# A change to a kernel

A Trainium2 kernel in Tile. Each change is traced through the code before it is run; then its result is given, and at the end why.

## The inputs

From the reference program:

~~~python
D_MODEL = 1024
BATCH = 1
SEQ = 512
DEPTH = 1
MIX_WIDTH = D_MODEL
POOL_WIDTH = MIX_WIDTH // 2
POOL_WINDOWS = (2, 4, 8, 16)
POOL_GROUPS = len(POOL_WINDOWS)
POOL_CH = POOL_WIDTH // POOL_GROUPS
ATTN_WIDTH = MIX_WIDTH - POOL_WIDTH
HEAD_DIM = 64
ATTN_HEADS = ATTN_WIDTH // HEAD_DIM
IN_COLS = POOL_WIDTH + 3 * ATTN_WIDTH
BLOCK = 256
TOP_K_BLOCKS = 3
QCHUNK = 64
NUM_BUCKETS = 32
MAX_DISTANCE = 1024
D_FF = 4 * D_MODEL
PLE_DIM = 256
EPS = 1e-6
NEG = -1e30
kernel_name = "hybrid_pool_moba_layer"
_first_inputs = setup_inputs
_drawn_inputs = setup_inputs
def setup_inputs(seed: int = 0) -> dict:
    key = jax.random.key(seed)
    ks = jax.random.split(key, 16)
    f32 = jnp.float32
    nrm = lambda k, shape, fan: jax.random.normal(k, shape, f32) * (fan ** -0.5)
    gain = lambda k: 1.0 + 0.02 * jax.random.normal(k, (DEPTH, D_MODEL), f32)
    return {
        "x": jax.random.normal(ks[0], (BATCH, SEQ, D_MODEL), f32),
        "p": jax.random.normal(ks[1], (DEPTH, BATCH, SEQ, PLE_DIM), f32),
        "w_in": nrm(ks[2], (DEPTH, D_MODEL, IN_COLS), D_MODEL),
        "w_pool": nrm(ks[3], (DEPTH, POOL_GROUPS, POOL_CH, POOL_CH), POOL_CH),
        "pool_scale": 1.0 + 0.02 * jax.random.normal(ks[4], (DEPTH, POOL_WIDTH), f32),
        "w_out": nrm(ks[5], (DEPTH, MIX_WIDTH, D_MODEL), MIX_WIDTH),
        "rel_bias": 0.5 * jax.random.normal(ks[6], (NUM_BUCKETS, ATTN_HEADS), f32),
        "g_mix_pre": gain(ks[7]),
        "g_mix_post": gain(ks[8]),
        "g_mlp_pre": gain(ks[9]),
        "g_mlp_post": gain(ks[10]),
        "w_up": nrm(ks[11], (DEPTH, D_MODEL, D_FF), D_MODEL),
        "w_down": nrm(ks[12], (DEPTH, D_FF, D_MODEL), D_FF),
        "w_ple_proj": nrm(ks[13], (DEPTH, PLE_DIM, D_MODEL), PLE_DIM),
        "w_ple_gate": nrm(ks[14], (DEPTH, D_MODEL, D_MODEL), D_MODEL),
    }
def setup_inputs(seed=0):
    import zlib
    import numpy as np
    out = dict(_first_inputs(seed))
    spreads = {}
    factors = {'pool_scale': 4.091,
     'g_mix_pre': 3.852,
     'g_mix_post': 4.154,
     'g_mlp_pre': 4.442,
     'g_mlp_post': 5.272}
    for name, (base, spread) in spreads.items():
        noise = np.random.default_rng([zlib.crc32(name.encode()), seed]).standard_normal(out[name].shape)
        drawn = base * np.exp(spread * noise) if base else spread * noise
        out[name] = __import__('jax').numpy.asarray(drawn.astype(out[name].dtype))
    for name, factor in factors.items():
        out[name] = (out[name] * factor).astype(out[name].dtype)
    return out
def setup_inputs(seed=0):
    import zlib
    import numpy as np
    out = dict(_drawn_inputs(seed))
    spreads = {}
    factors = {'pool_scale': 2.805,
     'g_mix_post': 7.561,
     'g_mlp_pre': 24.722,
     'g_mlp_post': 41.384,
     'rel_bias': 4.977,
     'w_ple_gate': 21.648,
     'p': 5.963,
     'w_ple_proj': 5.944}
    for name, (base, spread) in spreads.items():
        noise = np.random.default_rng([zlib.crc32(name.encode()), seed]).standard_normal(out[name].shape)
        drawn = base * np.exp(spread * noise) if base else spread * noise
        out[name] = __import__('jax').numpy.asarray(drawn.astype(out[name].dtype))
    for name, factor in factors.items():
        out[name] = (out[name] * factor).astype(out[name].dtype)
    return out
~~~

## The kernel

This version passes the check below.

~~~python
import math
from contextlib import ExitStack
import concourse.bass as bass
import concourse.tile as tile
from concourse import mybir
from concourse.masks import make_identity
from concourse._compat import with_exitstack
F32 = mybir.dt.float32
F32R = mybir.dt.float32r
AF = mybir.ActivationFunctionType
ALU = mybir.AluOpType
P = 128
NB = 32
MAX_DIST = 1024
EPS = 1e-6
NEG = -1e30
BIG = 3.0e38
UD = 1024
RAW = 3
SLOTS = 4
MORE = 2
NCH = 4
AHEAD = 5
def bucket_starts(n):
    exact = NB // 2
    starts = list(range(exact))
    for i in range(NB - exact):
        starts.append(math.ceil(exact * (MAX_DIST / exact) ** (i / (NB - exact)) - 1e-9))
    return [s for s in starts if s < n]
@with_exitstack
def hybrid_layer(ctx: ExitStack, tc: tile.TileContext, x, p, w_in, w_pool, pool_scale, w_out,
                 rel_bias, g_mix_pre, g_mix_post, g_mlp_pre, g_mlp_post, w_up, w_down,
                 w_ple_proj, w_ple_gate, out):
    nc = tc.nc
    S, D = x.shape[1], x.shape[2]
    H = rel_bias.shape[1]
    FF = w_up.shape[2]
    PW = pool_scale.shape[1]
    AW = D - PW
    DH = AW // H
    NT, ND = S // P, D // P
    NG = w_pool.shape[1]
    PLE = p.shape[3]
    NPK = PLE // P
    HALF = D // 2
    FC = FF // NCH // P
    LO, HI = slice(0, HALF), slice(HALF, D)
    x2, p2, out2 = x[0], p[0, 0], out[0]
    w_in, w_pool, w_out = w_in[0], w_pool[0], w_out[0]
    w_up, w_down = w_up[0], w_down[0]
    w_ple_proj, w_ple_gate = w_ple_proj[0], w_ple_gate[0]
    const = ctx.enter_context(tc.tile_pool(name="const", bufs=1))
    small = ctx.enter_context(tc.tile_pool(name="small", bufs=8))
    wts = ctx.enter_context(tc.tile_pool(name="wts", bufs=1))
    act = ctx.enter_context(tc.tile_pool(name="act", bufs=1))
    ps = ctx.enter_context(tc.tile_pool(name="ps", bufs=1, space=bass.MemoryType.PSUM))
    def psum(tag, bufs, shape=(P, 512)):
        return ps.tile(list(shape), F32, tag=tag, bufs=bufs, name=f"ps_{tag}")
    def one():
        return psum("one", 3)
    def four():
        return psum("four", 3)
    def f32(ap):
        return ap.bitcast(F32)
    units, groups, loaded = [], {}, {}
    def rows(group, w, k0, nk, c0, cols, order=None):
        per = UD // cols
        for k in order or range(0, nk, per):
            src = w[(k0 + k) * P:(k0 + k + per) * P, c0:c0 + cols]
            groups.setdefault(group, []).append(len(units))
            units.append((src.rearrange("(k q) c -> q k c", q=P), per, k))
    qc, kc, vc = PW, PW + AW, PW + 2 * AW
    rows("e0", w_ple_proj, 0, NPK, 0, 512)
    rows("v", w_in, 0, ND, vc, 512)
    fill = [["q1", "k1<"], ["k1>", "p3"], ["q2", "k2<"], ["k2>", "p2"], ["q3", "k3<"],
            ["k3>", "p1"], ["p0"], []]
    for name in ["q0", "k0"] + [n for n in sum(fill, []) if n[-1] != ">"]:
        base = {"q": qc, "k": kc, "p": 0}[name[0]]
        rows(name[:2], w_in, 0, ND, base + int(name[1]) * P, P)
    for hf in range(2):
        rows(f"o{hf}", w_out, 0, ND, hf * HALF, 512, (2, 4, 0, 6))
    rows("e1", w_ple_proj, 0, NPK, HALF, 512)
    for c in range(NCH):
        for f in range(FC):
            rows(f"u{c}_{f}", w_up, 0, ND, (c * FC + f) * P, P)
        for hf in range(2):
            rows(f"d{c}_{hf}", w_down, c * FC, FC, hf * HALF, 512)
    for hf in range(2):
        rows(f"s{hf}", w_ple_gate, 0, ND, hf * HALF, 512)
    by_pool = set(range(1, groups["u0_0"][0] + AHEAD + 3)) - set(groups["v"][1::2])
    def split(dst_hi, dst_lo, src, lo=None):
        nc.scalar.copy(dst_hi, src)
        return (lo or nc.vector).tensor_tensor(dst_lo, src, f32(dst_hi), op=ALU.subtract)
    free = [(wts, s) for s in range(SLOTS)]
    nxt, landed, made = [0], {}, {}
    def load():
        while free and nxt[0] < len(units):
            i = nxt[0]
            nxt[0] += 1
            pool, s = free.pop(0)
            src, n, _ = units[i]
            raw = wts.tile([P, UD], F32, tag="raw", bufs=RAW, name="raw")
            hi = pool.tile([P, UD], F32R, tag=f"wh{s}", bufs=1, name=f"wh{s}")
            lo = pool.tile([P, UD], F32R, tag=f"wl{s}", bufs=1, name=f"wl{s}")
            raw_k = raw.rearrange("q (k c) -> q k c", k=n)
            parts = 1 if i else n
            for part in range(parts):
                k = slice(part * n // parts, (part + 1) * n // parts)
                landed[i] = nc.sync.dma_start(raw_k[:, k, :], src[:, k, :]).ins
            for part in range(parts):
                c = slice(part * UD // parts, (part + 1) * UD // parts)
                made[i] = split(hi[:, c], lo[:, c], raw[:, c],
                                nc.gpsimd if i in by_pool else nc.vector).ins
            loaded[i] = [t.rearrange("q (k c) -> q k c", k=n) for t in (hi, lo)] + [(pool, s)]
    def done(u):
        free.append(loaded.pop(u)[2])
        load()
    def three(o, sh, sl, mh, ml, start, stop):
        nc.tensor.matmul(o, sh, mh, start=start, stop=False)
        nc.tensor.matmul(o, sh, ml, start=False, stop=False)
        nc.tensor.matmul(o, sl, mh, start=False, stop=stop)
    def features(group, ah, al, o, c=slice(0, None), last=True):
        (u,) = groups[group]
        wh, wl, _ = loaded[u]
        for k in range(ND):
            three(o, wh[:, k, :], wl[:, k, :], ah[:, k, c], al[:, k, c], k == 0, k == ND - 1)
        if last:
            done(u)
    def tokens(group, ah, al, ts, os, last, c=slice(0, None)):
        us = groups[group]
        for u in us:
            wh, wl, _ = loaded[u]
            _, n, k = units[u]
            for t, o in zip(ts, os):
                col = slice(t * P, (t + 1) * P)
                for j in range(n):
                    three(o, ah[:, k + j, col], al[:, k + j, col], wh[:, j, c], wl[:, j, c],
                          u == us[0] and j == 0, u == us[-1] and j == n - 1)
            if last:
                done(u)
    ident = const.tile([P, P], F32, name="ident")
    make_identity(nc, ident)
    eps = const.tile([P, 1], F32, name="eps")
    nc.vector.memset(eps, EPS)
    def table(f, after):
        t = small.tile([P, 1], F32, tag="table", bufs=2, name="table")
        nc.scalar.activation(t, after, f)
    def spread(pool, g, name):
        t = pool.tile([P, D], F32, name=name)
        src = bass.AP(tensor=g.tensor, offset=g.offset, ap=[[0, P], [1, D]])
        nc.sync.dma_start(t, src)
        return t
    isd = 1.0 / math.sqrt(D)
    def mean_square(acc, src, junk):
        nc.scalar.activation(junk, src, AF.Square, scale=isd, accum_out=acc)
    def rstd(ms, more):
        s = small.tile([P, 1], F32, name="rs_s")
        nc.scalar.activation(s, ms, AF.Sqrt, bias=more)
        v = small.tile([P, 1], F32, name="rs_v")
        nc.vector.tensor_add(v, ms, more)
        r = small.tile([P, 1], F32, name="rs_r")
        nc.vector.reciprocal(r, s)
        e = small.tile([P, 1], F32, name="rs_e")
        nc.vector.scalar_tensor_tensor(e, r, v, r, op0=ALU.mult, op1=ALU.mult)
        nc.vector.tensor_scalar(e, e, -0.5, 1.5, op0=ALU.mult, op1=ALU.add)
        o = small.tile([P, 1], F32, name="rs_o")
        nc.vector.tensor_mul(o, r, e)
        return o
    def to_features(src, dst_h, dst_l, t, b0, b1):
        for b in range(b0, b1, 4):
            tp = psum("tp", 2, (P, 4, P))
            for k in range(4):
                turned = nc.tensor.transpose(
                    tp[:, k, :], src[:, (b - b0 + k) * P:(b - b0 + k + 1) * P], ident)
            c = slice(t * P, (t + 1) * P)
            split(dst_h[:, b:b + 4, c], dst_l[:, b:b + 4, c], tp)
        return turned.ins
    keep = ctx.enter_context(tc.tile_pool(name="keep", bufs=1))
    pp = [keep.tile([P, NT, HALF], F32, name="pp0")]
    pT_h = keep.tile([P, NPK, S], F32R, name="pT_h")
    pT_l = keep.tile([P, NPK, S], F32R, name="pT_l")
    aT_h = act.tile([P, ND, S], F32R, tag="aTh", name="aT_h")
    aT_l = act.tile([P, ND, S], F32R, tag="aTl", name="aT_l")
    xt = x2.rearrange("(t q) d -> t q d", q=P)
    ypool = tc.alloc_tile_pool(name="ypool", bufs=1, side="right", reuse_waits="tile")
    Yh = ypool.tile([P, ND, S], F32R, name="Yh")
    Yl = ypool.tile([P, ND, S], F32R, name="Yl")
    begin = tc.alloc_tile_pool(name="begin", bufs=1, side="right", reuse_waits="tile")
    p_sb = begin.tile([P, NT, PLE], F32, name="p_sb")
    for k in range(NPK):
        c = slice(k * P, (k + 1) * P)
        nc.sync.dma_start(p_sb[:, :, c], p2[:, c].rearrange("(t q) c -> q t c", q=P))
    table(AF.Sqrt, eps)
    xs = [begin.tile([P, D], F32, name=f"x{t}") for t in range(NT)]
    held = free[1:]
    del free[1:]
    load()
    nc.sync.dma_start(xs[0], xt[0])
    gpre = spread(begin, g_mix_pre, "gpre")
    for k in range(NPK):
        tp = psum("tp", 2, (P, 4, P))
        for t in range(NT):
            nc.tensor.transpose(tp[:, t, :], p_sb[:, t, k * P:(k + 1) * P], ident)
        split(pT_h[:, k, :], pT_l[:, k, :], tp.rearrange("q t c -> q (t c)"))
    nc.sync.dma_start(xs[1], xt[1])
    free.extend(held)
    load()
    with tc.issue_after(landed[groups["v"][2]]):
        for t in range(2, NT):
            nc.sync.dma_start(xs[t], xt[t])
    for t in range(NT):
        ms = small.tile([P, 1], F32, name="ms")
        an = begin.tile([P, D], F32, tag="an", bufs=2, name="an")
        mean_square(ms, xs[t], an)
        r = rstd(ms, eps)
        for hf in range(2):
            c = slice(hf * HALF, (hf + 1) * HALF)
            nc.vector.scalar_tensor_tensor(an[:, c], xs[t][:, c], r, gpre[:, c],
                                           op0=ALU.mult, op1=ALU.mult)
            to_features(an[:, c], aT_h, aT_l, t, 4 * hf, 4 * hf + 4)
    def embed(hf, bank, ts):
        for t in ts:
            o = bank()
            tokens(f"e{hf}", pT_h, pT_l, [t], [o], t == NT - 1)
            (nc.scalar.copy if hf else nc.vector.tensor_copy)(pp[hf][:, t, :], o)
    embed(0, four, range(NT))
    table(AF.Exp, r)
    begin.release()
    with (tc.tile_pool(name="att", bufs=1, side="right", reuse_waits="tile") as att,
          tc.tile_pool(name="heads", bufs=1, side="right", reuse_waits="tile") as heads):
        vs = att.tile([P, NT, H, 2, DH], F32R, name="vs")
        for t in range(NT):
            o = four()
            tokens("v", aT_h, aT_l, [t], [o], t == NT - 1)
            split(vs[:, t, :, 0, :], vs[:, t, :, 1, :], o.rearrange("q (h d) -> q h d", h=H))
        W = S + P
        tab = const.tile([H, NB], F32, name="tab")
        nc.sync.dma_start(tab, rel_bias.rearrange("b h -> h b"))
        line = heads.tile([H, W], F32, name="line")
        starts = bucket_starts(S)
        with tc.issue_after(made[groups["v"][2]]):
            for b, s0 in enumerate(starts):
                e = starts[b + 1] if b + 1 < len(starts) else S
                nc.gpsimd.tensor_copy(line[:, S - e:S - s0], tab[:, b:b + 1].to_broadcast([H, e - s0]))
            nc.gpsimd.memset(line[:, S:], NEG)
        lines = []
        for h in range(0, H, 2):
            rep = tc.dram_tile([2, P, W], F32, name=f"lines{h}")
            nc.sync.dma_start(rep, line[h:h + 2, None, :].to_broadcast([2, P, W]))
            lines.append(rep)
        def bias_tile(h):
            t = heads.tile([P, S], F32, tag="T", bufs=2, name="T")
            rep = lines[h // 2]
            off = rep.offset + (h % 2) * P * W + P - 1
            nc.sync.dma_start(t, bass.AP(tensor=rep.tensor, offset=off, ap=[[W - 1, P], [1, S]]))
            return t
        prow = const.tile([NG, P], F32, name="prow")
        nc.sync.dma_start(prow, pool_scale[0].rearrange("(g c) -> g c", c=P))
        wp = att.tile([P, NG, P], F32, tag="S3", bufs=2, name="wp")
        nc.sync.dma_start(wp, w_pool.rearrange("g c d -> c g d"))
        wph = heads.tile([P, NG, P], F32R, name="wph")
        wpl = heads.tile([P, NG, P], F32R, name="wpl")
        split(wph, wpl, wp)
        psc = const.tile([P, NG], F32, name="psc")
        tpp = psum("tp", 2)
        nc.tensor.transpose(tpp[:, :NG], prow, ident[:NG, :NG])
        nc.vector.tensor_copy(psc, tpp[:, :NG])
        PAD = 16
        cnt = const.tile([P, PAD], F32, name="cnt")
        nc.gpsimd.iota(cnt, pattern=[[1, PAD]], base=1, channel_multiplier=0,
                       allow_small_or_imprecise_dtypes=True)
        rc = const.tile([P, PAD], F32, name="rc")
        nc.vector.reciprocal(rc, cnt)
        def pool_group(g):
            w = 2 << g
            o = one()
            features(f"p{g}", aT_h, aT_l, o)
            u = heads.tile([P, PAD + S], F32, tag="pu", bufs=1, name="pu")
            nc.gpsimd.memset(u[:, :PAD], 0.0)
            nc.scalar.copy(u[:, PAD:], o)
            cur, s = u, 1
            while s < w:
                nxt = heads.tile([P, PAD + S], F32, tag="pw", bufs=2, name="pw")
                nc.gpsimd.memset(nxt[:, :PAD], 0.0)
                nc.gpsimd.tensor_tensor(nxt[:, PAD:], cur[:, PAD:], cur[:, PAD - s:PAD - s + S],
                                        op=ALU.add)
                cur, s = nxt, 2 * s
            m = w - 1
            e = small.tile([P, PAD], F32, name="edge", bufs=2)
            nc.vector.tensor_mul(e[:, :m], cur[:, PAD:PAD + m], rc[:, :m])
            nc.vector.tensor_sub(e[:, :m], e[:, :m], u[:, PAD:PAD + m])
            d = u[:, PAD:]
            nc.vector.scalar_tensor_tensor(d, cur[:, PAD:], 1.0 / w, d, op0=ALU.mult,
                                           op1=ALU.subtract)
            nc.vector.tensor_copy(d[:, :m], e[:, :m])
            dh = heads.tile([P, S], F32R, tag="dh", bufs=1, name="dh")
            dl = heads.tile([P, S], F32R, tag="dl", bufs=1, name="dl")
            split(dh, dl, d)
            return g, dh, dl
        def pool_out(g, dh, dl):
            o = one()
            three(o, wph[:, g, :], wpl[:, g, :], dh, dl, True, True)
            nc.scalar.activation(Yh[:, g, :], o, AF.Copy, scale=psc[:, g:g + 1])
            nc.vector.scalar_tensor_tensor(Yl[:, g, :], o, psc[:, g:g + 1], f32(Yh[:, g, :]),
                                           op0=ALU.mult, op1=ALU.subtract)
        scale = DH ** -0.5
        half = [slice(0, DH), slice(DH, P)]
        qs, ks, kl = {}, {}, {}
        begun = {}
        def project(name):
            j, part, name = int(name[1]), name[2:], name[:2]
            o = begun.pop(name) if part == ">" else one()
            if part == "<":
                begun[name] = o
                features(name, aT_h, aT_l, o[:, :S // 2], slice(0, S // 2), False)
                return
            c = slice(S // 2 if part else 0, S)
            features(name, aT_h, aT_l, o[:, c], c)
            if name[0] == "q":
                for i in range(2):
                    a, b = half[i], half[1 - i]
                    t = heads.tile([P, S], F32R, tag="qs", bufs=3, name="qs")
                    nc.scalar.activation(t[a], o[a], AF.Copy, scale=scale)
                    nc.vector.scalar_tensor_tensor(t[b], o[a], scale, f32(t[a]), op0=ALU.mult,
                                                   op1=ALU.subtract)
                    qs[2 * j + i] = t
            else:
                lo = heads.tile([P, S], F32R, tag="kl", bufs=2, name="kl")
                for i in range(2):
                    a, b = half[i], half[1 - i]
                    t = heads.tile([P, S], F32R, tag="ks", bufs=3, name="ks")
                    split(t[a], lo[a], o[a])
                    nc.scalar.copy(t[b], o[a])
                    ks[2 * j + i] = t
                kl[j] = lo
        def scores(h, T):
            r = half[h % 2]
            q, k, lo = qs[h], ks[h], kl[h // 2]
            probs = []
            for t in range(NT):
                w = (t + 1) * P
                wide = max(w, 2 * P)
                c = slice(t * P, (t + 1) * P)
                o = four()
                nc.tensor.matmul(o[:, :wide], q[:, c], k[:, :wide], start=True, stop=False)
                nc.tensor.matmul(o[:, :wide], q[r, c], lo[r, :wide], start=False, stop=True)
                st = small.tile([P, 4], F32, name="st", bufs=10)
                a = att.tile([P, w], F32, tag=f"S{t}", bufs=2, name="a")
                lag = S - w
                nc.vector.tensor_tensor_reduce(a, o[:, :w], T[:, lag:lag + w], -1.0, BIG,
                                               ALU.add, ALU.min, st[:, 0:1])
                nc.scalar.activation(a, a, AF.Exp, bias=st[:, 0:1], scale=-1.0,
                                     accum_out=st[:, 1:2])
                nc.vector.reciprocal(st[:, 2:3], st[:, 1:2])
                nc.vector.tensor_scalar(a, a, st[:, 2:3], None, op0=ALU.mult)
                probs.append(a)
            return probs
        STEP = S - P
        LEN = STEP * (NT - 1) + S
        def turn(probs):
            ph = att.tile([P, LEN], F32R, tag="ph", bufs=1, name="ph")
            pl = att.tile([P, LEN], F32R, tag="pl", bufs=1, name="pl")
            z = slice(STEP * (NT - 1) + S - 2 * P, STEP * (NT - 1) + S - P)
            nc.gpsimd.memset(f32(ph[:, z]), 0.0)
            nc.gpsimd.memset(f32(pl[:, z]), 0.0)
            for t in range(NT):
                tp = psum("tp", 2, (P, 4, P))
                for k in range(t + 1):
                    nc.tensor.transpose(tp[:, k, :], probs[t][:, k * P:(k + 1) * P], ident)
                dst = [bass.AP(tensor=a.tensor, offset=a.offset + t * P,
                               ap=[list(a.ap[0]), [STEP, t + 1], [1, P]]) for a in (ph, pl)]
                split(*dst, tp[:, :t + 1, :])
            return ph, pl
        pair = []
        def values(h, ph, pl):
            o = one()
            for k in range(NT):
                q0 = min(k * P, S - 2 * P)
                v = vs[:, k, h, :, :].rearrange("q a d -> q (a d)")
                c = slice(STEP * k + q0, STEP * k + S)
                nc.tensor.matmul(o[:, q0:], v, ph[:, c], start=k == 0, stop=False)
                nc.tensor.matmul(o[:, q0:], v, pl[:, c], start=False, stop=k == NT - 1)
            r, j = half[h % 2], NG + h // 2
            if h % 2 == 0:
                pair[:] = [att.tile([P, S], F32, tag="y", bufs=1, name="y")]
            y = pair[0]
            nc.scalar.copy(y[r], o[half[1]])
            nc.vector.tensor_add(y[r], y[r], o[half[0]])
            if h % 2:
                split(Yh[:, j, :], Yl[:, j, :], y)
        project("q0")
        project("k0")
        pend, pooled = None, []
        T = bias_tile(0)
        for h in range(H):
            probs = scores(h, T)
            if h + 1 < H:
                T = bias_tile(h + 1)
            before = len(pooled)
            for name in fill[h]:
                if name[0] == "p":
                    pooled.append(pool_group(int(name[1])))
                else:
                    project(name)
            if pend is not None:
                values(*pend)
            pend = (h, *turn(probs))
            for _ in range(before):
                pool_out(*pooled.pop(0))
        values(*pend)
    wmore = ctx.enter_context(tc.tile_pool(name="wmore", bufs=1, reuse_waits="tile"))
    free.extend((wmore, SLOTS + s) for s in range(MORE))
    load()
    mlp = ctx.enter_context(tc.tile_pool(name="mlp", bufs=1, reuse_waits="tile"))
    mid = tc.alloc_tile_pool(name="mid", bufs=1, reuse_waits="tile")
    h_sb = mlp.tile([P, NT, D], F32, name="h_sb")
    pp.append(mlp.tile([P, NT, HALF], F32, name="pp1"))
    gpost, gmlp = spread(mid, g_mix_post, "gpost"), spread(mid, g_mlp_pre, "gmlp")
    for t in range(NT):
        nc.sync.dma_start(h_sb[:, t, :], xt[t])
    table(AF.Sqrt, probs[NT - 1][:, 0:1])
    def junk(n):
        return mlp.tile([P, n], F32, tag="rq", bufs=4, name="junk")
    ts = list(range(NT))
    ms0 = [small.tile([P, 1], F32, name="ms0") for _ in ts]
    mg = [mid.tile([P, D], F32, name=f"mg{t}") for t in ts]
    os = [four(), four(), four(), one()]
    tokens("o0", Yh, Yl, ts, os, True)
    for t in ts:
        mean_square(ms0[t], os[t], junk(HALF))
        nc.vector.tensor_scalar(ms0[t], ms0[t], EPS, None, op0=ALU.add)
        nc.vector.tensor_mul(mg[t][:, LO], os[t], gpost[:, LO])
    mT_h = act.tile([P, ND, S], F32R, tag="aTh", name="mT_h")
    mT_l = act.tile([P, ND, S], F32R, tag="aTl", name="mT_l")
    for t in ts:
        o = four() if t else one()
        tokens("o1", Yh, Yl, [t], [o], t == NT - 1)
        with tc.high_priority():
            ms = small.tile([P, 1], F32, name="ms")
            mean_square(ms, o, junk(HALF))
            m, h = mg[t], h_sb[:, t, :]
            nc.vector.tensor_mul(m[:, HI], o, gpost[:, HI])
            r = rstd(ms, ms0[t])
            nc.vector.scalar_tensor_tensor(h, m, r, h, op0=ALU.mult, op1=ALU.add)
            ms = small.tile([P, 1], F32, name="ms")
            mean_square(ms, h, m)
            r = rstd(ms, eps)
            for hf in range(2):
                c = slice(hf * HALF, (hf + 1) * HALF)
                nc.vector.scalar_tensor_tensor(m[:, c], h[:, c], r, gmlp[:, c], op0=ALU.mult,
                                               op1=ALU.mult)
                turned = to_features(m[:, c], mT_h, mT_l, t, 4 * hf, 4 * hf + 4)
        if t == 1:
            first_half = turned
    embed(1, one, ts[:2])
    with tc.issue_after(first_half):
        embed(1, one, ts[2:])
    mid.release()
    ypool.release()
    late = ctx.enter_context(tc.tile_pool(name="late", bufs=1, side="right", reuse_waits="tile"))
    end = ctx.enter_context(tc.tile_pool(name="end", bufs=1, reuse_waits="tile"))
    facc = end.tile([P, NT, D], F32, name="facc")
    gfin = spread(end, g_mlp_post, "gfin")
    fs = [small.tile([P, 2], F32, name="fs") for _ in ts]
    def up(c, f, fh, fl, cols=slice(0, S), last=True):
        n = cols.stop - cols.start
        o = one()[:, :n]
        features(f"u{c}_{f}", mT_h, mT_l, o, cols, last)
        r = mlp.tile([P, n], F32, tag="rq", bufs=4, name="r")
        q = mlp.tile([P, n], F32, tag="rq", bufs=4, name="q")
        nc.scalar.activation(r, o, AF.Relu)
        nc.vector.tensor_mul(q, r, r)
        split(fh[:, f, cols], fl[:, f, cols], q)
    for c in range(NCH):
        if c == 1:
            table(AF.Sigmoid, facc[:, 0, 0:1])
        fh = late.tile([P, FC, S], F32R, tag="fh", bufs=1, name="fh")
        fl = late.tile([P, FC, S], F32R, tag="fl", bufs=1, name="fl")
        ahead = AHEAD if c == 0 else 0
        for f in range(ahead):
            up(c, f, fh, fl, slice(0, S // 2), False)
        for f in range(FC):
            up(c, f, fh, fl, slice(S // 2 if f < ahead else 0, S))
        for hf in range(2):
            cc = slice(hf * HALF, (hf + 1) * HALF)
            if c < NCH - 1:
                os = [four(), four(), four(), one()]
                tokens(f"d{c}_{hf}", fh, fl, ts, os, True)
                for t in ts:
                    if c == 0:
                        nc.scalar.copy(facc[:, t, cc], os[t])
                    else:
                        nc.vector.tensor_add(facc[:, t, cc], facc[:, t, cc], os[t])
                continue
            if hf == 0:
                hT_h = act.tile([P, ND, S], F32R, tag="aTh", name="hT_h")
                hT_l = act.tile([P, ND, S], F32R, tag="aTl", name="hT_l")
            for t in ts:
                o = four()
                tokens(f"d{c}_{hf}", fh, fl, [t], [o], t == NT - 1)
                with tc.high_priority():
                    d, h = facc[:, t, :], h_sb[:, t, :]
                    nc.vector.tensor_add(d[:, cc], d[:, cc], o)
                    mean_square(fs[t][:, hf:hf + 1], d[:, cc], junk(HALF))
                    nc.vector.tensor_mul(d[:, cc], d[:, cc], gfin[:, cc])
                    if hf == 0:
                        nc.vector.tensor_scalar(fs[t][:, 0:1], fs[t][:, 0:1], EPS, None, op0=ALU.add)
                        continue
                    r = rstd(fs[t][:, 1:2], fs[t][:, 0:1])
                    for b in range(2):
                        bb = slice(b * HALF, (b + 1) * HALF)
                        nc.vector.scalar_tensor_tensor(h[:, bb], d[:, bb], r, h[:, bb],
                                                       op0=ALU.mult, op1=ALU.add)
                        to_features(h[:, bb], hT_h, hT_l, t, 4 * b, 4 * b + 4)
    ot = out2.rearrange("(t q) d -> t q d", q=P)
    for hf in range(2):
        for t in ts:
            tail = hf == 1 and t == NT - 1
            for c0, n in ((0, HALF // 2), (HALF // 2, HALF // 2)) if tail else ((0, HALF),):
                cc = slice(hf * HALF + c0, hf * HALF + c0 + n)
                o = four()[:, :n]
                tokens(f"s{hf}", hT_h, hT_l, [t], [o], t == NT - 1 and c0 + n == HALF,
                       slice(c0, c0 + n))
                g = mlp.tile([P, n], F32, tag="rq", bufs=4, name="g")
                nc.scalar.activation(g, o, AF.Sigmoid)
                nc.vector.tensor_mul(g, g, pp[hf][:, t, c0:c0 + n])
                nc.vector.tensor_add(g, g, h_sb[:, t, cc])
                nc.sync.dma_start(ot[t][:, cc], g)
_INS = ['x', 'p', 'w_in', 'w_pool', 'pool_scale', 'w_out', 'rel_bias', 'g_mix_pre', 'g_mix_post',
        'g_mlp_pre', 'g_mlp_post', 'w_up', 'w_down', 'w_ple_proj', 'w_ple_gate']
_OUTS = [((1, 512, 1024), 'float32')]
def kernel(**inputs):
    import numpy as _np
    import concourse.bacc as _bacc
    import concourse.tile as _tile
    from concourse import mybir as _mybir
    from concourse.bass_utils import run_bass_kernel_spmd as _run
    nc = _bacc.Bacc("TRN2", target_bir_lowering=False, num_devices=1)
    arrays, args = {}, []
    for name in _INS:
        a = _np.ascontiguousarray(inputs[name])
        arrays[f"in_{name}_dram"] = a
        args.append(nc.dram_tensor(f"in_{name}_dram", a.shape, _mybir.dt.from_np(a.dtype), kind="ExternalInput").ap())
    for i, (shape, dtype) in enumerate(_OUTS):
        dt = _mybir.dt.from_np(_np.dtype(dtype))
        args.append(nc.dram_tensor(f"out_{i}_dram", shape, dt, kind="ExternalOutput").ap())
    with _tile.TileContext(nc, schedule_with_timeline_sim=True) as tc:
        hybrid_layer(tc, *args)
    r = _run(nc, [arrays], core_ids=[0])
    got = tuple(r.results[0][f"out_{i}_dram"] for i in range(len(_OUTS)))
    return got[0]
~~~

## The check

Each version is built for the chip and then run in the instruction-level simulator with its race detector on. The run must end, and the outputs must be finite and agree with the reference within bounds. A version can fail by a data race, a semaphore race, a deadlock, NaN or inf, wrong values, a read of memory that it has not written, or a refusal by the build. The simulator fills memory that was never written with NaN and refuses most reads of bytes that still belong to an earlier tile. Tile gives a tile its slot at its first write; tiles of one tag take their slots in the order in which the code first writes them, while other ready work may be reordered; a deadlock over slots is found when the kernel is built. The race detector takes semaphore waits and drains, with what follows from them, as order. Queue order serves between TensorE's matmuls and transposes, except in the row-tile case below; on another engine it does not order a compute instruction's write after an earlier compute instruction's read, whatever the distance. It also counts as data races, when nothing orders them, two engines on one PSUM bank and 32-partition quadrant, reads included; two matmuls from different row tiles of one tiling mode into one bank and quadrant; and two Pool instructions in which different Q7 cores both read or both write the same 16 partitions, the cores being counted from each operand's start partition. A wait on an engine's compute instruction covers its earlier compute instructions. Most reads of SBUF or PSUM bytes last written under another tensor's name are refused, padding included.

## Change 1, to the kernel above

~~~diff
--- before.py
+++ after.py
@@ -243,16 +243,12 @@
                 e = starts[b + 1] if b + 1 < len(starts) else S
                 nc.gpsimd.tensor_copy(line[:, S - e:S - s0], tab[:, b:b + 1].to_broadcast([H, e - s0]))
             nc.gpsimd.memset(line[:, S:], NEG)
-        lines = []
-        for h in range(0, H, 2):
-            rep = tc.dram_tile([2, P, W], F32, name=f"lines{h}")
-            nc.sync.dma_start(rep, line[h:h + 2, None, :].to_broadcast([2, P, W]))
-            lines.append(rep)
+        lines = tc.dram_tile([H, W], F32, name="lines")
+        nc.sync.dma_start(lines, line)
         def bias_tile(h):
             t = heads.tile([P, S], F32, tag="T", bufs=2, name="T")
-            rep = lines[h // 2]
-            off = rep.offset + (h % 2) * P * W + P - 1
-            nc.sync.dma_start(t, bass.AP(tensor=rep.tensor, offset=off, ap=[[W - 1, P], [1, S]]))
+            off = lines.offset + h * W + P - 1
+            nc.sync.dma_start(t, bass.AP(tensor=lines.tensor, offset=off, ap=[[-1, P], [1, S]]))
             return t
         prow = const.tile([NG, P], F32, name="prow")
         nc.sync.dma_start(prow, pool_scale[0].rearrange("(g c) -> g c", c=P))
~~~

### Trace

1. The diff has one hunk. It removes the list `lines` of four DRAM tiles `[2, P, W]`, each written by a broadcast DMA from two rows of `line`. It adds one DRAM tile `lines` of `[H, W]`, written by `nc.sync.dma_start(lines, line)`. In `bias_tile` the offset becomes `lines.offset + h * W + P - 1` and the pattern `[[-1, P], [1, S]]`. Tag `T` (2 slots, `[128, 512]` fp32) keeps its shape. No PSUM bank and no other tag is touched.

2. Constants: S = 512, P = 128, W = 640, H = ATTN_HEADS = 512 / 64 = 8. The DRAM tile has 8 × 640 = 5120 elements, or 20 KiB, and `line` is `[8, 640]` in SBUF. The two shapes agree and both are F32, so there is no cast, and an SP DMA may carry the copy.

3. Are the old and new addresses equal in value? Old: replica row q of head h, at column `P - 1 + q*(W - 1) + s`, minus the row start `q*W`, gives column `127 - q + s`. New: `h*640 + 127 - q + s`, which is column `127 - q + s` of head h. Partition 0 reads columns 127..638, partition 64 reads 63..574, partition 127 reads 0..511. All values match the old ones.

4. Is any access out of bounds? For h = 0 the lowest element is offset 127 - 127 = 0 and the highest is 127 + 511 = 638. For h = 3 the range is 1920..2558. For h = 7 it is 4480 to 4480 + 638 = 5118, under 5120. Each head's range stays in its own row of 640, so no read leaves the tensor.

5. Are all read bytes written? The copies fill `line[:, S - e:S - s0]`. The buckets start at 0 and the last uses e = S = 512, so they cover columns 0..511. The memset `line[:, S:]` covers 512..639. The DMA writes all 640 columns of 8 rows to `lines`, under that name. Column 638 at most is read, so nothing unwritten is read.

6. Can a DRAM-side pattern have a negative step in its leading dimension? The partition rule, one row per step of dim 0, concerns SBUF and PSUM operands; this side is DRAM. The destination `t` is an ordinary `[128, 512]` SBUF tile. On the source each descriptor moves a contiguous run of the last dim: 512 × 4 = 2048 bytes, starting at a 4-byte-aligned address. The last dim has step 1, so it is not split by element. The Trainium skill does not say that a DMA step may not be negative; for VectorE it names a step of -1 as usable, which is another engine. The step is a signed number in the address sum, and every computed address is non-negative, as step 4 shows.

7. Does dependency tracking see the read as a reader of `lines`? The hand-made AP carries `tensor=lines.tensor`, as the old one carried `rep.tensor`. A tracker that takes the extent of the pattern from offset upward only would form, for head 0, a range beginning at 127 instead of 0. Would an edge to the writer be lost? The sole writer covers 0..5119 in one DMA. Any range formed from the start offset `h*640 + 127` with 512 elements going up overlaps that write, so even a lopsided interval meets it and the RAW edge exists. No later write to `lines` occurs, so no WAR on it can be missed.

8. Overlapping source rows: partition q and q + 1 share 511 elements. A source may repeat elements, as the skill page on DMA says; only a destination must name each once. `t` names each element once.

9. Ordering of write then read: both DMAs are issued from SP, and queue order does not order data, as the Trainium skill's DMA page states. Tile inserts the semaphore wait from the edge of step 7. The slots of `T` rotate: heads 0 and 1 take both slots, head 2 waits for the four `tensor_tensor_reduce` reads of head 0. That is unchanged, since `scores(h, T)` is coded before `bias_tile(h + 1)`.

10. Do removed instructions take away a wait? The four broadcast DMAs read `line`; the single DMA now does, waiting on the Pool copies and memset behind `made[groups["v"][2]]`. The `heads` pool release after `values(*pend)` covers `line` and `T` as before. One DMA replaces four, and tag `T` keeps its two slots and the order of its writes and reads, with no other SBUF or PSUM tag touched, so no slot cycle forms. Descriptors: 128 rows over 16 engines, 8 each, far below 65,535.

11. The bias values stay as the scores use them, with NEG in columns from 512. No fault follows from the code. The riskiest new access is the descending source `ap=[[-1, P], [1, S]]`; its base `+ P - 1` keeps the lowest address at `h * W`, and the one full write of `lines` precedes it. What remains open is whether the builder accepts a negative step. The forecast is a pass.

Verdict before the run: it passes the check (chance of passing: 83 in 100).

### Result

The version was refused by the build.

~~~text
ValueError: I-581: neuron-cc cannot compile the DMA traced at kernel.py:251. Its source access pattern on lines_485 is [[-1, 128], [1, 512]] ([step, count] in elements, after Bass reshaped it to match the other side), starting at element 127. Dim 0 has a step of -1, and only a later dim may step backwards through DRAM. Issue one DMA for each step of dim 0, or copy in forward order and reorder afterwards (a matmul with a flipped identity reverses the partitions of finite values).
  line 545, in kernel: r = _run(nc, [arrays], core_ids=[0])
~~~

## Trying a fix

The build refuses the source of the DMA at kernel.py:251, pattern `[[-1, 128], [1, 512]]` from element 127. Those numbers are `ap=[[-1, P], [1, S]]` in `bias_tile` with h = 0 and offset `P - 1`. Step 6 asked about this negative leading step and step 11 left it open; neither found it at fault. The old pattern reached the same columns with a leading step of `W - 1` through replicated rows, so the change's new step set the refusal off. A repair must step forward over partitions without the replicas. Storing `line` reversed does so: distance d moves to column `P + d`, NEG to columns 0 to 127, and partition q reads upward from `1 + q`. The free dimension then arrives reversed, so the sole reader, `tensor_tensor_reduce`, has to read `T` backwards from column `w - 1`. No other DMA steps backwards.

~~~diff
--- before.py
+++ after.py
@@ -242,12 +242,12 @@
             for b, s0 in enumerate(starts):
                 e = starts[b + 1] if b + 1 < len(starts) else S
-                nc.gpsimd.tensor_copy(line[:, S - e:S - s0], tab[:, b:b + 1].to_broadcast([H, e - s0]))
-            nc.gpsimd.memset(line[:, S:], NEG)
+                nc.gpsimd.tensor_copy(line[:, P + s0:P + e], tab[:, b:b + 1].to_broadcast([H, e - s0]))
+            nc.gpsimd.memset(line[:, :P], NEG)
         lines = tc.dram_tile([H, W], F32, name="lines")
         nc.sync.dma_start(lines, line)
         def bias_tile(h):
             t = heads.tile([P, S], F32, tag="T", bufs=2, name="T")
-            off = lines.offset + h * W + P - 1
-            nc.sync.dma_start(t, bass.AP(tensor=lines.tensor, offset=off, ap=[[-1, P], [1, S]]))
+            off = lines.offset + h * W + 1
+            nc.sync.dma_start(t, bass.AP(tensor=lines.tensor, offset=off, ap=[[1, P], [1, S]]))
             return t
         prow = const.tile([NG, P], F32, name="prow")
@@ -343,6 +343,7 @@
                 st = small.tile([P, 4], F32, name="st", bufs=10)
                 a = att.tile([P, w], F32, tag=f"S{t}", bufs=2, name="a")
-                lag = S - w
-                nc.vector.tensor_tensor_reduce(a, o[:, :w], T[:, lag:lag + w], -1.0, BIG,
+                back = bass.AP(tensor=T.tensor, offset=T.offset + w - 1,
+                               ap=[list(T.ap[0]), [-1, w]])
+                nc.vector.tensor_tensor_reduce(a, o[:, :w], back, -1.0, BIG,
                                                ALU.add, ALU.min, st[:, 0:1])
                 nc.scalar.activation(a, a, AF.Exp, bias=st[:, 0:1], scale=-1.0,
~~~

Every DMA step is now positive. Head 7 reads at most element 4480 + 1 + 127 + 511 = 5119, inside 5120. For query 128t + q and key k, the read meets column `128 + 128t + q - k`, the same bias or NEG as before. No tile or PSUM bank is added. The new risk is the backward free-dimension read in SBUF, columns `w - 1` down to 0: the builder or its dependency tracking might mishandle it. Partition steps stay ordinary, so a pass is likelier. Chance of passing: 79 in 100.

The patched version passed the check.

The run confirms that the build accepts the forward DMA source and the backward VectorE read, and that the values agree; the patched version was not run on a chip. The hunks were tested together, so none is proven alone. The patch cures the fault for the check and keeps the single DRAM tile; it gives up the forward read of `T`. "Every DMA step is now positive" is false: `spread` loads with `ap=[[0, P], [1, D]]`, a step of 0. "A repair must step forward over partitions" is too strong as well: the message also offers one DMA for each step of dim 0.

## Why change 1 failed

The message supplies the deciding rule: dim 0 of a DMA's source pattern in DRAM may not step backwards, and only a later dim may. Before the change, the replicas protected this load: the row advance of 640 absorbed the shift of one back per partition, which left +639 on dim 0. The values and bounds of the changed load were right; only its form was refused.

On a chip. The build refuses this version, so no program exists and nothing reaches a chip.

The trace in hindsight. Step 6 went wrong. It asked the right question, whether dim 0 may step negatively, and answered with "The step is a signed number in the address sum, and every computed address is non-negative". That treats legality as address arithmetic. Its only evidence for a step of -1 was VectorE, where the step of ±1 is on the innermost dim, so it said nothing of a DMA's dim 0.

The printed code gave a warning: the replicas turned the backward shift into `[W - 1, P]`, a positive dim 0. Why 128 copies were kept per head was never asked. The builder rule itself is first printed in the message.

Step 11 then left open "whether the builder accepts a negative step" and still forecast a pass. Its "No fault follows from the code" is false for the same reason. It named the right access but relied on the base `+ P - 1`, which settles only bounds. The column ranges, the 5118 limit, the shared 511 elements and the written columns recount correctly. The message lets a later dim step backwards through DRAM, so the direction alone was not the fault. The patched version shows only that a backward step in a later dim of a VectorE operand passes, which is another rule.

To carry over. When a change rewrites a DMA's DRAM access pattern by hand, check the sign of dim 0's step, in the pattern as Bass reshapes it, as well as its addresses: this build refuses a negative step there. If the old code paid for replicas that kept that step positive, ask what they were for.
